# A change to a kernel

A Trainium2 kernel in raw Bass. Each change is traced through the code before it is run; then its result is given, and at the end why.

## The inputs

From the reference program:

~~~python
D_MODEL = 1024
BATCH = 1
SEQ = 256
DEPTH = 2
POOL_WINDOWS = (2, 4, 8, 16)
N_POOL_GROUPS = len(POOL_WINDOWS)
POOL_WIDTH = D_MODEL // 2
POOL_GROUP = POOL_WIDTH // N_POOL_GROUPS
RET_HEADS = 4
RET_QK_DIM = 64
RET_V_DIM = 128
RET_WIDTH = RET_HEADS * RET_V_DIM
RET_CHUNK = 128
ROPE_BASE = 10000.0
AB_SPLITS = (POOL_WIDTH,
             POOL_WIDTH + RET_HEADS * RET_QK_DIM,
             POOL_WIDTH + 2 * RET_HEADS * RET_QK_DIM,
             POOL_WIDTH + 2 * RET_HEADS * RET_QK_DIM + RET_WIDTH)
AB_IN = POOL_WIDTH + 2 * RET_HEADS * RET_QK_DIM + 2 * RET_WIDTH
AB_OUT_IN = POOL_WIDTH + RET_WIDTH
HGRN_HEADS = 8
HGRN_EXPAND = 128
HGRN_FDIM = HGRN_HEADS * HGRN_EXPAND
HGRN_V_DIM = D_MODEL // HGRN_HEADS
HGRN_CHUNK = 32
C_SPLITS = (HGRN_FDIM, 2 * HGRN_FDIM, 2 * HGRN_FDIM + D_MODEL)
C_IN = 2 * HGRN_FDIM + 2 * D_MODEL
PEER_HEADS = 8
PEER_NKEYS = 128
PEER_EXPERTS = PEER_NKEYS * PEER_NKEYS
PEER_KEY_DIM = 256
PEER_HALF = PEER_KEY_DIM // 2
def setup_inputs(seed=0):
    out = dict(first_inputs(seed))
    for name, value in second_inputs(seed + 1).items():
        if name != "x":
            out[name + "_2"] = value
    return out
def setup_inputs(seed=0):
    import zlib
    import numpy as np
    out = dict(_drawn_inputs(seed))
    spreads = {}
    factors = {'pool_scale': 3.306, 'ret_norm_g': 3.698, 'hgrn_norm_g': 4.118}
    for name, (base, spread) in spreads.items():
        noise = np.random.default_rng([zlib.crc32(name.encode()), seed]).standard_normal(out[name].shape)
        drawn = base * np.exp(spread * noise) if base else spread * noise
        out[name] = jnp.asarray(drawn.astype(out[name].dtype))
    for name, factor in factors.items():
        out[name] = (out[name] * factor).astype(out[name].dtype)
    return out
~~~

## The kernel

This version passes the check below. Parts that the changes do not touch are left out, as marked.

~~~python
from contextlib import ExitStack
import numpy as np
import concourse.bass as bass
from concourse import mybir
F32 = mybir.dt.float32
F32R = mybir.dt.float32r
BF16 = mybir.dt.bfloat16
FP16 = mybir.dt.float16
U32 = mybir.dt.uint32
ALU = mybir.AluOpType
ACT = mybir.ActivationFunctionType
AX = mybir.AxisListType.X
P = 128
D = 1024
DC = D // P
T = 256
NT = T // P
META = 16
TM = T + META
SLOTS = 3
# ... lines 21 to 23 left out
KEYS = 128
TOPK = 16
EARLY = KEYS // 2
# ... lines 27 to 32 left out
GATE_UNIT = 2.0 ** 15
GB = 16
HALF = GB // 2
PER = GB // 4
BATCHES = T // GB
# ... lines 38 to 43 stand in the diff
RH = 4
CH = 8
CCH = 32
SG, SR, SP_ = 4, 6, 64
SH = SG * SR
SW = SH * SP_
DN_ALPHA = 4.0 ** 0.25
LN_EPS = 1e-5
RMS_EPS = 1e-6
STREAM = [("ab_in", 8, "col"), ("ab_wide", 8, "wide"), ("ab_out", 8, "row"),
          ("wq0", HP, "col"), ("u0", KEYS, "col"), ("v0", KEYS, "row"),
          ("c_in", 16, "col"), ("c_wide", 8, "wide"), ("c_gate", 8, "col"), ("c_out", 8, "row"),
          ("wq1", HP, "col"), ("u1", KEYS, "col"), ("v1", KEYS, "row"),
          ("s_in", 21, "col"), ("s_gate", 12, "wide"), ("s_conv", 12, "col"), ("s_out", 16, "row"),
          ("wq2", HP, "col"), ("u2", KEYS, "col"), ("v2", KEYS, "row")]
PARTS_OF = {"ab": ("in", "wide", "out"), "c": ("in", "wide", "gate", "out"), "s": ("in", "gate", "conv", "out")}
RMS_AFTER = ("s", "peer2")
BUSY = {"ab": (0, 0, 12), "peer0": (0, 0, 0), "c": (0, 0, 0), "peer1": (0, 0, 0), "s": (0, 0, 0), "peer2": (12, 6, 6)}
STAGES = ("ab", "peer0", "c", "peer1", "s", "peer2")
STAGE_OF = {f"{x}_{part}": x for x in ("ab", "c", "s") for part in ("in", "wide", "gate", "conv", "out")} | {
    f"{x}{n}": f"peer{n}" for x in ("wq", "u", "v") for n in range(3)}
class Slab:
    def __init__(self, base, turn=None):
        self.base, self.turn = base, turn
    def __add__(self, n):
        return Slab(self.base + n, self.turn)
    def __sub__(self, n):
        return Slab(self.base - n, self.turn)
    @property
    def slot(self):
        return self.base % SLOTS
    def index(self, less=0):
        n = self.base - less
        return n if self.turn is None else self.turn * SLOTS + n
    def round(self, times=1, more=0):
        n = (self.base // SLOTS) * times + more
        return n if self.turn is None else self.turn * times + n
class Batch:
    def __init__(self, base, turn=None):
        self.base, self.turn = base, turn
    def index(self):
        return self.base if self.turn is None else self.turn * TURN + self.base
    def slab(self, first, n):
        at = first + self.base * PER + n
        return Slab(at) if self.turn is None else Slab(at, self.turn * (TURN * PER // SLOTS))
class Steps:
    def __init__(self, eng, sem):
        self.eng, self.sem, self.n = eng, sem, 0
# ... lines 92 to 99 stand in the diff
        self.stages = stages
        self.first, self.kind, self.cols_before, self.rows_before = {}, [], [0], [0]
        self.count = {}
        for name, n, kind in STREAM:
            if STAGE_OF[name] not in stages:
                continue
            self.count[name] = n
# ... lines 107 to 117 left out
        def sem(name):
            self.sem_names.append(name)
            return ctx.enter_context(nc.semaphore(name))
# ... lines 121 to 126 left out
        self.big = sb("work", [P, KEYS * T])
        self.c_hi = [sb(f"c_hi{i}", [P, T], F32R) for i in range(SLOTS)]
        self.c_lo = [sb(f"c_lo{i}", [P, T], F32R) for i in range(SLOTS)]
# ... lines 130 to 142 left out
        self.small = sb("small", [P, 128])
        self.col = [ps(f"col{i}", [P, 512]) for i in range(SLOTS)]
        self.misc = ps("misc", [P, 512])
        self.acc = [ps(f"acc{i}", [P, 512]) for i in range(4)]
# ... lines 147 to 149 left out
        self.used = sem("slab_used")
# ... lines 151 to 154 left out
        self.h_saved = sem("h_saved")
        self.h_back = sem("h_loaded_back")
        self.param = [sem(f"norm_param{i}_loaded") for i in range(3)]
        self.dve_step = sem("dve_step")
# ... lines 159 to 164 stand in the diff
        self.xhi = sem("x_hi_ready")
        self.x_ready = sem("x_ready")
        self.rms_in = sem("rms_input_ready")
        self.meta_ready = sem("meta_normed")
        self.var = sem("variance_ready")
        self.sq = sem("squares_ready")
        self.std = sem("std_ready")
# ... lines 172 to 206 left out
    def rows(self, s, more=0):
        n = self.rows_before[s.base] + more
        return n if s.turn is None else s.turn * SLOTS + n
# ... lines 210 to 222 left out
class Waits:
    def __init__(self, eng):
        self.eng, self.seen = eng, {}
    def next(self, sem, n=1):
        self.skip(sem, n)
        self.eng.wait_ge(sem, self.seen[sem.name])
    def skip(self, sem, n):
        self.seen[sem.name] = self.seen.get(sem.name, 0) + n
    def count(self, sem):
        return self.seen.get(sem.name, 0)
G_AT = (0, 2 * D, 4 * D)
NORMED = 6 * D
# ... lines 235 to 243 left out
def view(t, at, *shape, p=P):
    n = int(np.prod(shape))
    v = t[0:p, at:at + n]
    if len(shape) == 1:
        return v
    names = "abcd"[:len(shape)]
    sizes = dict(zip(names[1:], shape[1:], strict=True))
    return v.rearrange(f"p ({' '.join(names)}) -> p {' '.join(names)}", **sizes)
class Lay:
    def __init__(self, k, at, end=KEYS * T):
        self.k, self.at, self.end = k, at, end
# ... lines 255 to 262 left out
def sync_program(k, sp):
    w = Waits(sp)
    def put(name, s, n):
        if s.turn is not None or s.base >= SLOTS:
            sp.wait_ge(k.lo[s.slot], s.round())
        src = k.d[name][:, n, :] if name[0] == "v" else k.d[name][n, :, :]
        sp.dma_start(k.ring[s.slot][:, :], src).then_inc(k.load[s.slot], 16)
    def stream(name, at=0, to=None):
        first = k.first[name]
        to = k.count[name] if to is None else to
# ... lines 273 to 280 left out
    def row(name, dst, i, sem):
        src = k.d[name][i:i + 1, :]
        sp.dma_start(dst, src.to_broadcast([P, src.shape[1]])).then_inc(sem, 16)
    def load(dst, name, i):
        sp.dma_start(dst, k.d[name]).then_inc(k.mload[i], 16)
    def params(stage, between=lambda: None):
        def one_row(src, dst, sem):
            row(*src[:1], dst, src[1], sem)
# ... lines 289 to 292 left out
        def norm(slot, gain, bias=None):
# ... lines 294 to 326 left out
    def peer(n):
        layer = int(k.stages[n][4])
        wq, at = f"wq{layer}", SLOTS + 1
        quarters = [(t, half) for t in range(NT) for half in range(2)]
        stream(wq, SLOTS if n == 0 else 0, at)
        if n:
            sp.wait_ge(k.h_part, k.parts_before(f"peer{layer}"))
# ... lines 334 to 339 left out
        at = 0
        for t, half in quarters:
# ... lines 342 to 346 left out
        values, at = f"v{layer}", EARLY + 6
# ... lines 348 to 356 left out
        for t, half in quarters:
# ... lines 358 to 366 left out
    sp.dma_start(view(k.big, JUNK, P), k.d["iota"]).then_inc(k.iota, 16)
# ... lines 368 to 385 left out
    for t in range(NT):
        src = view(k.big, NORMED + t * D, D) if k.stages[-1] in ("s", "peer2") else k.h[:, t, :]
        for half in range(2):
            cut = slice(half * 512, (half + 1) * 512)
            sp.wait_ge(k.h_part, 4 * len(k.stages) - 3 + 2 * t + half)
            sp.dma_start(k.out[t * P:(t + 1) * P, cut], src[:, cut]).then_inc(k.stored, 16)
    sp.wait_ge(k.stored, 32 * NT)
def split_rest(k, eng, s):
    eng.wait_ge(k.hi[s.slot], s.round(1, 1))
    eng.tensor_tensor(k.w_lo[s.slot][:, :], k.ring[s.slot][:, :], k.w_hi[s.slot][:, :].bitcast(F32),
                      ALU.subtract).then_inc(k.lo[s.slot], 1)
def gpsimd_program(k, pool):
# ... lines 398 to 407 left out
    def peer(layer):
# ... lines 409 to 424 left out
class Tensor:
# ... lines 426 to 438 left out
    def features(self, s, n=T, fresh=False, at=0, bank=None):
        k = self.k
        bank = k.col[s.slot] if bank is None else bank
# ... lines 442 to 450 left out
        ins.then_inc(k.used, 1)
# ... lines 452 to 464 left out
    def wide(self, s, c, banks, at=0):
        k = self.k
        self.slab_ready(s)
        for t in range(NT):
            cut = slice(at + t * P, at + (t + 1) * P)
            for half in range(2):
                n = slice(half * 512, (half + 1) * 512)
# ... lines 472 to 486 stand in the diff
        ones = k.ident[:, :].bitcast(BF16)
        for _ in range(n):
# ... lines 489 to 497 stand in the diff
            self.w.next(k.rms_in, 2)
            self.keep_busy(12)
    def transpose_x(self, src, meta, parts, busy, normed):
        k, pe = self.k, self.pe
        if meta is not None:
# ... lines 503 to 507 left out
        if normed:
            self.while_normed(meta is not None)
        for t in range(NT):
            self.keep_busy(busy[t])
            for half in range(2):
                if parts:
                    pe.wait_ge(k.h_part, parts - 4 + 2 * t + half + 1)
                for c in range(4):
                    ins = pe.transpose(k.acc[t * 2 + half][:, c * P:(c + 1) * P],
                                       src[t][:, (4 * half + c) * P:(4 * half + c + 1) * P], k.ident[:, :])
                ins.then_inc(k.xt, 1)
        self.keep_busy(busy[NT])
    def peer(self, layer):
        k, pe, w = self.k, self.pe, self.w
        first = k.first[f"wq{layer}"]
# ... lines 523 to 547 left out
        first = late
# ... lines 549 to 558 left out
        def gates(b, late, wait=True):
# ... lines 560 to 570 left out
        def gate_pass(late, slab):
            def batch(b, wait=True, to=PER):
                gates(b, late, wait)
                for n in range(to):
                    slab(b, n)
            batch(Batch(0), wait=False)
            with pe.Fori(0, TURNS - 1) as i:
                for n in range(1, 1 + TURN):
                    batch(Batch(n, i))
            for n in range(BATCHES - TURN, BATCHES):
                batch(Batch(n), to=PER - 1 if late and n == BATCHES - 1 else PER)
        gate_pass(False, lambda b, n: self.features(b.slab(first + EARLY, n)))
        values = k.first[f"v{layer}"]
        pe.wait_ge(k.g_used, k.gates_before(layer, 1))
        self.row_slab(Slab(values), start=True)
        pe.wait_ge(k.evac, k.cols_before[values])
# ... lines 587 to 604 stand in the diff
            return self.split_matmuls(k.acc[t * 2 + half][:, :], (k.c_hi[slot][:, cut], k.c_lo[slot][:, cut]),
                                      (k.w_hi[slot][:, cols], k.w_lo[slot][:, cols]), False, n == last,
                                      skip_group_check=True)
        for n in (last - 1, last):
            pe.wait_ge(k.coef[n % SLOTS], k.rows_in_slot(Slab(n), 1))
            self.slab_ready(Slab(n))
            for half in range(2):
# ... lines 612 to 624 stand in the diff
    pe.wait_ge(k.xload, 16 * NT)
    for name in k.stages:
        if name == "s" or k.after_s(name):
            src = [view(k.big, NORMED + t * D, D) for t in range(NT)]
        else:
            src = [k.h[:, t, :] for t in range(NT)]
        meta = view(k.big, NORMED + 2 * D, D, p=META) if name == "s" else None
        e.transpose_x(src, meta, k.parts_before(name), BUSY[name], name in ("peer0", "c", "peer1", "s"))
# ... lines 633 to 635 left out
        if name[:4] == "peer":
            e.peer(int(name[4]))
        else:
            MIXERS[name](k).tensor(e)
class Scalar:
# ... lines 641 to 643 left out
        self.own = Steps(act, k.act_step)
    def split_lead(self, s):
        k, act = self.k, self.act
        if s.turn is None and s.base >= k.total:
            return
        if s.turn is not None or s.base >= SLOTS:
            act.wait_ge(k.used, s.index(SLOTS - 1))
        act.wait_ge(k.load[s.slot], s.round(16, 16))
        act.activation(k.w_hi[s.slot][:, :], k.ring[s.slot][:, :], ACT.Copy).then_inc(k.hi[s.slot], 1)
    def column(self, s, dst, func=ACT.Copy, n=T, src=None, lead=True):
        k, act = self.k, self.act
        act.wait_ge(k.used, s.index(-1))
        src = k.col[s.slot][:, 0:n] if src is None else src(k.col[s.slot])
        act.activation(dst, src, func).then_inc(k.evac, 1)
        if lead:
            self.split_lead(s + self.AHEAD)
    def leads(self, first, count):
        for n in range(count):
            self.split_lead(Slab(first + n + self.AHEAD))
    def wide(self, last, parts, sem):
        k, act = self.k, self.act
        act.wait_ge(k.used, last + 1)
        for bank, dst, func in parts:
            act.activation(dst, bank[:, :], func).then_inc(sem, 1)
    def lead_meta(self):
        k = self.k
        self.w.next(k.xt)
        self.act.activation(k.x_hi[:, :, 0:META], k.misc[:, 0:DC * META].rearrange("p (c t) -> p c t", c=DC),
                            ACT.Copy).then_inc(k.xhi, 1)
    def lead_x(self, tiles, at=0, halves=(0, 1)):
        k, act, w = self.k, self.act, self.w
        for t in tiles:
            for half in halves:
                w.next(k.xt)
                act.activation(k.x_hi[:, 4 * half:4 * half + 4, at + t * P:at + (t + 1) * P],
                               k.acc[t * 2 + half][:, :].rearrange("p (c t) -> p c t", c=4), ACT.Copy)\
                   .then_inc(k.xhi, 1)
    def std(self, src, dst, bias=0.0):
# ... lines 682 to 687 stand in the diff
        for half in range(2):
            self.square(k.acc[t * 2 + half][:, :], 2 * t + half, bias=k.small[:, 20 + t:21 + t])
    def tile_std(self, t, bias=0.0):
        self.std(self.k.small[:, 4 + t:5 + t], self.k.small[:, 8 + t:9 + t], bias)
    def square(self, src, n, bias=0.0):
        k, act, rows, cols = self.k, self.act, src.shape[0], src.shape[1]
        if self.w.count(k.sq):
            act.wait_ge(k.sq, self.w.count(k.sq))
        act.activation(view(k.big, JUNK, cols, p=rows), src, ACT.Square, bias=bias, accum_out=k.small[0:rows, 40 + n:41 + n])\
           .then_inc(k.sq, 1)
        self.w.skip(k.sq, 1)
    def tile_squares(self, t):
        k = self.k
        for half in range(2):
# ... lines 702 to 707 stand in the diff
        act.activation(k.small[:, 46:47], k.small[:, 47:48], ACT.Sqrt)
        if after == ("s",):
            self.w.next(k.meta, 16)
            self.square(MixS(k).meta, 2 * NT)
            self.tile_std(NT)
# ... lines 713 to 719 stand in the diff
                self.lead_x([1])
# ... lines 721 to 742 stand in the diff
            self.lead_x(range(NT), at=META)
    def peer(self, layer):
        k, act, w = self.k, self.act, self.w
        first = k.first[f"wq{layer}"]
        q = view(k.big, QT, HP, T)
        scores = view(k.big, SCORES, NT, HP * KEYS)
        def evacuate(quad):
            for t in range(NT):
                w.next(k.s_full)
                act.activation(scores[:, t, quad * 512:(quad + 1) * 512], k.acc[(2 * quad + t) % 4][:, :], ACT.Copy)\
# ... lines 753 to 757 left out
        first = k.first[f"u{layer}"]
        act_of = view(k.big, 0, KEYS, T)
# ... lines 760 to 775 left out
        act.activation(k.neg_i1[:, :], k.misc[:, 0:T], ACT.Copy, scale=-1.0).then_inc(k.i1_ready, 1)
        w.next(k.i1_ready)
        at = EARLY + (KEYS - EARLY) % UNROLL
# ... lines 779 to 784 left out
        def coef_lead(s):
            act.wait_ge(k.used, s.index(SLOTS - 1))
            act.activation(k.c_hi[s.slot][:, :], act_of[:, s.index(values), :], ACT.Copy).then_inc(k.coef_h, 1)
# ... lines 788 to 825 left out
        at = values + EARLY + SLOTS
# ... lines 827 to 833 left out
class Route:
    def __init__(self, k):
# ... lines 836 to 843 left out
        self.half = lay(HEADS, TOPK).bitcast(U32)
        self.half_b = lay(SELS).bitcast(BF16).rearrange("p (n two) -> p n two", two=2)
        self.sums = [lay(HEADS) for _ in range(NT)]
class Vector:
    def __init__(self, k, dve):
        self.k, self.dve, self.w = k, dve, Waits(dve)
        self.own = Steps(dve, k.dve_step)
        self.peer_ends = [k.first[f"v{n}"] for n in range(3) if f"v{n}" in k.first]
# ... lines 852 to 856 left out
    def rest_x(self, at=0, lead=None):
        k, dve, w = self.k, self.dve, self.w
        before = w.count(k.xhi)
        for half in range(2):
            for t in range(NT):
                dve.wait_ge(k.xhi, before + (3 if half == 0 and t else 2 * t + half + 1))
                cut = (slice(None), slice(4 * half, 4 * half + 4), slice(at + t * P, at + (t + 1) * P))
                dve.tensor_tensor(k.x_lo[cut], k.acc[t * 2 + half][:, :].rearrange("p (c t) -> p c t", c=4),
                                  k.x_hi[cut].bitcast(F32), ALU.subtract).then_inc(k.x_ready, 1)
# ... lines 866 to 886 stand in the diff
        self.own.do(dve.reciprocal(k.small[:, 12 + t:13 + t], k.small[:, 8 + t:9 + t]))
# ... lines 888 to 954 stand in the diff
        if t < NT:
            self.w.next(k.sq, 2)
            own.do(dve.tensor_tensor(sums, sums, k.small[:, 41 + 2 * t:42 + 2 * t], ALU.add))
            own.join()
# ... lines 959 to 973 stand in the diff
        k = self.k
        self.mean_square(NT)
        self.inverse_std(NT)
        self.w.next(k.param[2], 16)
        self.dve.scalar_tensor_tensor(view(k.big, NORMED + NT * D, D, p=META), MixS(k).meta,
                                      k.small[0:META, 12 + NT:13 + NT], view(k.big, G_AT[2], D)[0:META, :],
                                      ALU.mult, ALU.mult).then_inc(k.meta_ready, 1)
    def coef_early(self, src, s):
        k, dve = self.k, self.dve
        dve.tensor_copy(k.c_hi[s.slot][:, :], src).then_inc(k.coef_h, 1)
        self.coef_rest(src, s)
    def coef(self, src, s):
        k, dve = self.k, self.dve
        dve.wait_ge(k.used, s.index(SLOTS - 1))
        dve.tensor_copy(k.c_hi[s.slot][:, :], src).then_inc(k.coef_h, 1)
        dve.wait_ge(k.coef_h, k.rows(s, 1))
        dve.tensor_tensor(k.c_lo[s.slot][:, :], src, k.c_hi[s.slot][:, :].bitcast(F32),
                          ALU.subtract).then_inc(k.coef[s.slot], 1)
    def coef_rest(self, src, s):
# ... lines 993 to 997 left out
        dve, own = self.dve, self.own
# ... lines 999 to 1014 left out
        k, dve, own = self.k, self.dve, self.own
# ... lines 1016 to 1035 left out
        for half, dst in enumerate((r.i1[t], r.i2[t])):
# ... lines 1037 to 1052 left out
    def peer(self, layer):
        k, dve, w, own = self.k, self.dve, self.w, self.own
# ... lines 1055 to 1083 left out
        def compare_i2(b, late, wait=True):
# ... lines 1085 to 1091 left out
        def compare_i1(b, late):
            count = HALF if late else GB
# ... lines 1094 to 1121 left out
        compare_i2(Batch(0), 0, wait=k.gates_before(layer, 0) > 0)
# ... lines 1123 to 1126 left out
        first = k.first[f"v{layer}"]
        def early(n, i=None):
            b = Batch(n, i)
            after, pas = (Batch(n + 1, i), 0) if n + 1 < BATCHES else (Batch(0), 1)
# ... lines 1131 to 1145 left out
        def value(s):
            split_rest(k, dve, s)
            self.coef_rest(experts[:, s.index(first), :], s)
        def late(n, i=None):
            b = Batch(n, i)
            weigh(b, 1)
            value(b.slab(first, 3))
# ... lines 1153 to 1155 left out
            value(b.slab(first, 4))
            if n + 1 < BATCHES:
                gated(Batch(n + 1, i), 1)
            value(b.slab(first, 5))
# ... lines 1160 to 1170 stand in the diff
    e.own.join()
    e.own.do(dve.memset(k.small[:, 49:50], LN_EPS))
    dve.wait_ge(k.iota, 16)
    e.own.do(dve.tensor_copy(k.iota_b[:, :], view(k.big, JUNK, P)))
    dve.wait_ge(k.xload, 16 * NT)
    for name in k.stages:
        e.rest_x(META if name == "s" else 0, lead=Slab(0) if name == k.stages[0] else None)
        if name[:4] == "peer":
            e.peer(int(name[4]))
            last = k.first[f"v{name[4]}"] + KEYS - 1
        else:
            MIXERS[name](k).vector(e)
            last = k.first[f"{name}_out"] + k.count[f"{name}_out"] - 1
        if name in RMS_AFTER:
            e.finish_rms(name, last)
        else:
            before_s = name == "peer1"
            if before_s:
                e.norm_meta()
            e.layer_norm({"ab": 0, "c": 2}.get(name, 1), last, before_s)
def scalar_program(k, act):
# ... lines 1192 to 1200 left out
    for name in k.stages:
        if name[:4] == "peer":
            e.peer(int(name[4]))
            end = k.first[f"v{name[4]}"] + KEYS
        else:
            MIXERS[name](k).scalar(e)
            end = k.first[f"{name}_out"] + k.count[f"{name}_out"]
# ... lines 1208 to 1210 left out
class MixAB:
    HALF = 32
    PAD = 16
# ... lines 1214 to 1221 left out
        self.count = lay(POOLG, T)
# ... lines 1223 to 1225 left out
        self.gain = lay(RH * P)
# ... lines 1227 to 1238 left out
        self.var, self.std, self.inv = lay(NT * RH), lay(NT * RH), lay(NT * RH)
# ... lines 1240 to 1243 left out
        first = k.first["ab_in"]
# ... lines 1245 to 1294 left out
        first = k.first["ab_in"]
# ... lines 1296 to 1315 left out
    def vector(self, e):
        k, dve, w, own = self.k, e.dve, e.w, e.own
        m = k.m
        first = k.first["ab_in"]
# ... lines 1320 to 1326 left out
        end = self.PAD + T
        for j in range(POOLG):
            for g in range(j, POOLG):
                at = self.PAD - (2 ** (g + 1) - 2 ** (j + 1))
                src = self.u if j == 0 else self.win[(j - 1) % 2]
# ... lines 1332 to 1343 left out
        for n, (half, table) in enumerate(((0, self.cos), (1, self.sin), (1, self.cos), (0, self.sin))):
# ... lines 1345 to 1349 left out
        dve.tensor_tensor(self.rot[1], self.prod[2], self.prod[3], ALU.add).then_inc(m["rope_ready"], 1)
# ... lines 1351 to 1376 left out
        dve.tensor_scalar(self.var, self.mean_var[:, :, 1], LN_EPS, None, ALU.add).then_inc(k.var, 1)
        e.coef(self.y[:, SLOTS, :], Slab(out + SLOTS))
        w.next(k.std)
        own.do(dve.reciprocal(self.inv, self.std))
        own.join()
        for pair in range(2):
# ... lines 1383 to 1388 left out
            cut = slice(2 * pair * P, 2 * (pair + 1) * P)
            for t in range(NT):
                dve.tensor_tensor(self.o[:, t, cut], self.out[t][:, cut], self.g[:, t, cut], ALU.mult)\
                   .then_inc(m["ret_y"], 1)
        for n in range(SLOTS + 1, 8):
# ... lines 1394 to 1399 stand in the diff
    OUT_AHEAD = 0
    def __init__(self, k):
        self.k = k
        gate = k.first["c_gate"]
# ... lines 1404 to 1408 left out
        self.gain = lay(CH)
# ... lines 1410 to 1426 left out
        self.msq, self.var, self.std, self.inv = (lay(NT * CH) for _ in range(4))
# ... lines 1428 to 1447 left out
        first = k.first["c_in"]
# ... lines 1449 to 1536 left out
    def scalar(self, e):
        k, act, w = self.k, e.act, e.w
        m = k.m
        first = k.first["c_in"]
# ... lines 1541 to 1545 left out
        def exp(dst, half, ready, scale=1.0):
            act.activation(dst[:, halves[half], :], self.b[:, halves[half], :], ACT.Exp, scale=scale)\
               .then_inc(m[ready], 1)
# ... lines 1549 to 1579 left out
        def squares(group):
            t, half = self.GROUPS[group]
            w.next(m["c_out"])
            for h in range(4 * half, 4 * half + 4):
                n = t * CH + h
                ins = act.activation(self.y[:, t, h * P:(h + 1) * P], self.block(k.acc, t, h), ACT.Square,
                                     accum_out=self.msq[:, n:n + 1])
            ins.then_inc(m["c_msq"], 1)
        def std(t):
# ... lines 1589 to 1607 left out
    def vector(self, e):
        k, dve, w, own = self.k, e.dve, e.w, e.own
        m = k.m
        before = k.cols_before[k.first["c_in"]]
# ... lines 1612 to 1627 left out
        for half in halves:
# ... lines 1629 to 1636 left out
        last = self.b_last.rearrange("p h n -> p (h n)")
# ... lines 1638 to 1715 left out
        def states(group):
# ... lines 1717 to 1719 left out
            for n, bank in zip(self.chunks(t), self.outer_banks(t), strict=True):
                if step:
                    dve.wait_ge(m["c_state"], step)
                for h in range(half * 4, half * 4 + 4):
                    new = bank[:, h % 4 * P:(h % 4 + 1) * P]
                    if n:
                        ins = dve.scalar_tensor_tensor(self.state[n][:, h, :], self.state[n - 1][:, h, :],
                                                       decay[:, h, n:n + 1], new, ALU.mult, ALU.add)
# ... lines 1728 to 1737 left out
        for n in range(8):
            if n % 2 == 0:
                w.next(m["c_yT"])
            dve.wait_ge(k.evac, k.cols_before[gate + n + 1])
            yT = self.y_bank(n)[:, n % 2 * T:(n % 2 + 1) * T]
# ... lines 1743 to 1748 stand in the diff
    TAPS, SC_TAPS = 4, 3
    SC = 4
    UNIT = 3
    UNITS = SH // UNIT
# ... lines 1753 to 1777 left out
        self.after = lay(P)
        self.dt_bias, self.a_log, self.d_skip = lay(SH), lay(SH), lay(SH)
        self.gain = lay(self.XS)
# ... lines 1781 to 1789 left out
        self.sums = lay(3, NT + 1, SH)
        self.t = [lay(NT + 1, SH) for _ in range(5)]
        self.msq, self.var, self.std, self.inv = (lay(NT * SG) for _ in range(4))
# ... lines 1793 to 1808 left out
    def rows(self):
        return ((self.dt_bias, "dt_bias"), (self.a_log, "a_log"), (self.d_skip, "d_skip"))
# ... lines 1811 to 1816 left out
    def tensor(self, e):
        k, pe, w = self.k, e.pe, e.w
        m = k.m
        first = k.first["s_in"]
        before = k.cols_before[first]
# ... lines 1822 to 1834 left out
        def gate_slab(s, j):
# ... lines 1836 to 1849 left out
            ins.then_inc(k.used, 1)
# ... lines 1851 to 1972 left out
    def scalar(self, e):
        k, act, w = self.k, e.act, e.w
        m = k.m
        first = k.first["s_in"]
        before = k.cols_before[first]
        last = self.TAPS - 1
# ... lines 1979 to 1986 left out
        def last_tap(n):
            act.wait_ge(k.used, first + n + 1)
            if n > SLOTS:
                act.wait_ge(m["s_silu"], n - SLOTS)
            act.activation(self.conv[n % SLOTS], k.col[(first + n) % SLOTS][:, 0:TM], ACT.Copy,
                           scale=self.conv_w[:, n - 1, last:last + 1]).then_inc(m["s_tap"], 1)
        def gate(q):
            for t, bank in enumerate(self.gate_banks(first)):
                if t == 0:
                    w.next(m["s_z"])
                else:
                    act.wait_ge(k.used, first + self.INS + 4 * q + 4)
                act.activation(self.z[:, t, q * 512:(q + 1) * 512], bank[:, :], ACT.Copy).then_inc(m["s_zc"], 1)
        def squares(t):
            w.next(m["s_gated"])
            for g in range(SG):
                ins = act.activation(self.x[:, t, self.group(g)], self.y[:, t, self.group(g)], ACT.Square,
                                     accum_out=self.msq[:, t * SG + g:t * SG + g + 1])
            ins.then_inc(m["s_msq"], 1)
        w.next(k.mload[2], 16 * self.LOADS)
        for n in range(self.SLABS):
# ... lines 2008 to 2011 left out
            if n == 3:
                w.next(m["s_dtb"])
                act.activation(self.a_log, self.a_log, ACT.Exp).then_inc(m["s_exps"], 1)
                act.activation(self.t[1], self.t[0], ACT.Exp, scale=-1.0).then_inc(m["s_exps"], 1)
# ... lines 2016 to 2018 left out
            if n == 9:
                w.next(m["s_diff"])
                act.activation(self.sums, self.sums, ACT.Exp).then_inc(m["s_exp2"], 1)
            if n == 8:
                for b, t in enumerate((0, self.M)):
                    w.next(m["s_btokT"])
                    _, rows = self.tile(t)
                    act.activation(self.btok[0:rows, b, :], self.pair[b][0:rows, :], ACT.Copy).then_inc(m["s_btok"], 1)
# ... lines 2027 to 2049 left out
        for g in range(SG):
            for t in range(NT):
                at = t * SG + g
                ins = act.activation(self.y[:, t, self.group(g)], self.y[:, t, self.group(g)], ACT.Copy,
                                     scale=self.inv[:, at:at + 1])
# ... lines 2055 to 2060 left out
    def per_head(self, s, rows=P):
        return s.unsqueeze(2).to_broadcast([rows, s.shape[1], SP_])
    def vector(self, e):
        k, dve, w, own = self.k, e.dve, e.w, e.own
        m = k.m
        out = k.first["s_out"]
        first = k.first["s_in"]
        before = k.cols_before[first]
# ... lines 2069 to 2075 left out
        def conv(n):
            w.next(m["s_tap"])
            out, col, last = self.conv[n % SLOTS], k.col[(first + n) % SLOTS], self.TAPS - 1
# ... lines 2079 to 2107 left out
        def states(g):
# ... lines 2109 to 2115 left out
            dve.tensor_tensor(self.state[:, 1, cut], self.state[:, 1, cut], psum[1], ALU.add).then_inc(m["s_state"], 1)
# ... lines 2117 to 2135 left out
        def decays(j):
# ... lines 2137 to 2140 left out
            after = self.seg[j % 2][:, self.UNIT * P:]
# ... lines 2142 to 2154 left out
        def add_group(n):
# ... lines 2156 to 2161 left out
            dve.tensor_tensor(y, y, k.misc[:, 0:self.GW], ALU.add).then_inc(m["s_ysum"], 1)
        def short_copy(g):
            at = first + self.GATED + 3 * g
            dve.wait_ge(k.used, at + 1)
            dve.tensor_copy(self.sc_c, k.col[at % SLOTS][:, 0:self.SC_N]).then_inc(k.evac, 1)
        def short_conv(g):
            at = first + self.GATED + 3 * g + 1
            x, y = k.col[at % SLOTS][:, 0:self.SC_N], self.sc_y[:, g, :]
            dve.wait_ge(k.used, at + 1)
# ... lines 2171 to 2180 left out
        def short_gate(g):
            at = first + self.GATED + 3 * g + 2
            dve.wait_ge(k.used, at + 1)
# ... lines 2184 to 2194 left out
        for n in range(self.SLABS + 2):
# ... lines 2196 to 2205 left out
            if n == 4:
# ... lines 2207 to 2209 left out
                dve.tensor_scalar(self.t[2], z, 1.0, None, ALU.add).then_inc(m["s_w"], 1)
# ... lines 2211 to 2265 left out
            if n == self.SILU + 4:
                w.next(m["s_msq"], NT)
                dve.tensor_scalar(self.var, self.msq, 1.0 / self.GW, RMS_EPS, ALU.mult, ALU.add).then_inc(k.var, 1)
# ... lines 2269 to 2271 left out
            if n == 0:
                dve.wait_ge(k.used, first + 1)
                dve.tensor_copy(self.dt_rows[0:SH, :], k.col[first % SLOTS][0:SH, 0:TM]).then_inc(k.evac, 1)
            elif n < self.INS:
                conv(n)
            if n == 10:
                w.next(m["s_exp2"])
                own.do(dve.tensor_tensor(self.dt_decay, self.dt, self.sums[:, 2, :, :], ALU.mult))
                own.join()
            if n == self.SLABS:
                w.next(k.std)
                dve.reciprocal(self.inv, self.std).then_inc(k.rms_in, 1)
                w.skip(k.rms_in, 1)
        dve.wait_ge(k.evac, k.cols_before[out])
        e.coef(self.sc_y[:, SLOTS, :], Slab(out + SLOTS))
        for i in range(self.XS):
            s, yT = Slab(out + self.SC + i), self.banks[i // 2 % 4][:, i % 2 * T:(i % 2 + 1) * T]
            gain = self.gain[:, i:i + 1]
            if i % 2 == 0:
                w.next(m["s_yT"])
            dve.wait_ge(k.used, s.index(SLOTS - 1))
            dve.tensor_scalar(k.c_hi[s.slot][:, :], yT, gain, None, ALU.mult).then_inc(k.coef_h, 1)
# ... lines 2294 to 2299 stand in the diff
        k = Kernel(nc, ctx, dram, out, stages)
        block = ctx.enter_context(nc.Block())
        @block.sync
        def _(sp):
# ... lines 2304 to 2319 left out
def arrange(inputs):
# ... lines 2321 to 2323 left out
    half = [np.concatenate([np.arange(at + h * 64 + lo, at + h * 64 + lo + 32) for h in range(RH)])
            for lo in (0, 32) for at in (512, 768)]
# ... lines 2326 to 2353 left out
    count = np.arange(1, T + 1)
# ... lines 2355 to 2399 left out
~~~

## The check

Each version is built for the chip and then run in the instruction-level simulator with its race detector on. The run must end, and the outputs must be finite and agree with the reference within bounds. A version can fail by a data race, a semaphore race, a deadlock, NaN or inf, wrong values, a read of memory that it has not written, or a refusal by the build. The simulator fills memory that was never written with NaN and refuses most reads of bytes that still belong to an earlier tile. The race detector takes semaphore waits and drains, with what follows from them, as order. Queue order serves between TensorE's matmuls and transposes, except in the row-tile case below; on another engine it does not order a compute instruction's write after an earlier compute instruction's read, whatever the distance. It also counts as data races, when nothing orders them, two engines on one PSUM bank and 32-partition quadrant, reads included; two matmuls from different row tiles of one tiling mode into one bank and quadrant; and two Pool instructions in which different Q7 cores both read or both write the same 16 partitions, the cores being counted from each operand's start partition. A wait on an engine's compute instruction covers its earlier compute instructions. Most reads of SBUF or PSUM bytes last written under another tensor's name are refused, padding included.

## Change 1, to the kernel above

~~~diff
--- before.py
+++ after.py
@@ -38,6 +38,8 @@
 TURN = 3
 TURNS = BATCHES // TURN
 VREST = KEYS - EARLY
+ADDS = 2 * NT
+TAIL = ADDS + 2
 assert BATCHES * PER == EARLY and BATCHES == TURN * TURNS + 1 and TURN * PER % SLOTS == 0
 assert EXP_AT % UNROLL == 0 and (VREST - SLOTS) % SLOTS == 1
 POOLG = 4
@@ -92,8 +94,8 @@
     def do(self, ins):
         ins.then_inc(self.sem, 1)
         self.n += 1
-    def join(self):
-        self.eng.wait_ge(self.sem, self.n)
+    def join(self, n=None):
+        self.eng.wait_ge(self.sem, self.n if n is None else n)
 class Kernel:
     def __init__(self, nc, ctx, dram, out, stages):
         self.nc, self.d, self.out = nc, dram, out
@@ -159,6 +161,9 @@
         self.act_step = sem("act_step")
         self.h_part = sem("h_part_ready")
         self.tile_full = sem("tile_summed_in_psum")
+        self.bank_done = sem("slab_added_to_bank")
+        self.resid = sem("residual_in_bank")
+        self.sums = sem("row_sums_ready")
         self.half_done = sem("half_of_slab_done")
         self.mean = sem("mean_ready")
         self.xt = sem("x_transposed")
@@ -472,15 +477,20 @@
                 ins = self.split_matmuls(banks[t * 2 + half][:, :], (k.x_hi[:, c, cut], k.x_lo[:, c, cut]),
                                          (k.w_hi[s.slot][:, n], k.w_lo[s.slot][:, n]), c == 0, c == DC - 1)
         ins.then_inc(k.used, 1)
-    def rows(self, s, y_hi, y_lo, start, stop):
+    def rows(self, s, y_hi, y_lo, start, stop, mark=None):
         k = self.k
         self.slab_ready(s)
         for t in range(NT):
             for half in range(2):
+                bank = t * 2 + half
+                if mark and bank == mark - 1:
+                    self.w.next(k.resid)
                 cut, n = slice(t * P, (t + 1) * P), slice(half * 512, (half + 1) * 512)
                 ins = self.split_matmuls(k.acc[t * 2 + half][:, :], (y_hi[:, cut], y_lo[:, cut]),
                                          (k.w_hi[s.slot][:, n], k.w_lo[s.slot][:, n]), start, stop,
                                          skip_group_check=True)
+                if bank == mark and bank < ADDS - 1:
+                    ins.then_inc(k.bank_done, 1)
         ins.then_inc(k.used, 1)
     def keep_busy(self, n):
         k = self.k
@@ -489,9 +499,9 @@
             self.pe.matmul(k.col[2][:, 0:2 * P], ones[:, 0:P], ones, start=True, stop=True)
     def while_normed(self, before_s):
         k = self.k
-        self.keep_busy(8 if before_s else 12)
+        self.keep_busy(6 if before_s else 8)
         self.w.next(k.mean, 2)
-        self.keep_busy(16 if before_s else 20)
+        self.keep_busy(8)
         if before_s:
             self.w.next(k.rms_in)
             self.keep_busy(14)
@@ -587,18 +597,19 @@
         gate_pass(True, lambda b, n: self.row_slab(b.slab(values + 1, n)))
         first = values
         self.row_slab(Slab(first + EARLY))
-        with pe.Fori(0, VREST // SLOTS - 1) as i:
+        with pe.Fori(0, VREST // SLOTS - 2) as i:
             for p in range(SLOTS):
                 self.row_slab(Slab(first + EARLY + 1 + p, i))
         self.row_tail(first + KEYS)
-    def row_slab(self, s, start=False, stop=False):
+    def row_slab(self, s, start=False, stop=False, mark=None):
         k = self.k
         self.pe.wait_ge(k.coef[s.slot], k.rows_in_slot(s, 1))
-        self.rows(s, k.c_hi[s.slot], k.c_lo[s.slot], start, stop)
-    def row_tail(self, end):
+        self.rows(s, k.c_hi[s.slot], k.c_lo[s.slot], start, stop, mark)
+    def row_tail(self, end, begun=0):
         k, pe = self.k, self.pe
         last = end - 1
-        self.row_slab(Slab(end - SLOTS))
+        for bank in range(begun, ADDS):
+            self.row_slab(Slab(end - TAIL + bank), mark=bank)
         def part(n, t, half):
             slot = n % SLOTS
             cut, cols = slice(t * P, (t + 1) * P), slice(half * 512, (half + 1) * 512)
@@ -612,13 +623,16 @@
                 ins = part(n, 0, half)
         ins.then_inc(k.tile_full, 1)
         for half in range(2):
+            if half:
+                self.w.next(k.resid)
             part(last - 1, 1, half).then_inc(*((k.used, 1) if half else (k.half_done, 1)))
             part(last, 1, half).then_inc(*((k.used, 1) if half else (k.tile_full, 1)))
     def row_stage(self, name, count, at=0, to=None):
-        for n in range(at, count - SLOTS if to is None else to):
-            self.row_slab(Slab(self.k.first[name] + n), n == 0)
+        for n in range(at, count - TAIL if to is None else to):
+            mark = n - (count - TAIL)
+            self.row_slab(Slab(self.k.first[name] + n), n == 0, mark=mark if mark >= 0 else None)
         if to is None:
-            self.row_tail(self.k.first[name] + count)
+            self.row_tail(self.k.first[name] + count, max(0, at - (count - TAIL)))
 def tensor_program(k, pe):
     e = Tensor(k, pe)
     pe.wait_ge(k.const, 16)
@@ -682,6 +696,12 @@
         k, act = self.k, self.act
         self.w.next(k.var)
         act.activation(dst, src, ACT.Sqrt, bias=bias).then_inc(k.std, 1)
+    def row_sum(self, t, half):
+        k, n = self.k, 2 * t + half
+        if half == 0:
+            self.w.next(k.tile_full)
+        self.act.activation(view(k.big, NORMED + n * 512, 512), k.acc[n][:, :], ACT.Copy,
+                            accum_out=k.small[:, 16 + n:17 + n]).then_inc(k.sums, 1)
     def centred_squares(self, t):
         k = self.k
         self.w.next(k.mean)
@@ -702,6 +722,15 @@
             self.w.next(k.rms_in)
             self.square(k.h[:, t, half * 512:(half + 1) * 512], 2 * t + half)
         self.tile_std(t)
+    def summed_squares(self, t, last):
+        k = self.k
+        for half in range(2):
+            if half == 0:
+                self.w.next(k.tile_full)
+            elif t:
+                self.act.wait_ge(k.used, last + 1)
+            self.square(k.acc[t * 2 + half][:, :], 2 * t + half)
+        self.tile_std(t)
     def finish(self, name, end):
         k, act = self.k, self.act
         after = k.stages[k.stages.index(name) + 1:][:1]
@@ -713,7 +742,7 @@
         self.split_lead(Slab(end))
         if name in RMS_AFTER:
             for t in range(NT):
-                self.tile_squares(t)
+                self.summed_squares(t, end - 1)
             if after:
                 self.lead_x([0])
                 self.split_lead(Slab(end + 1))
@@ -721,22 +750,25 @@
                 self.split_lead(Slab(end + 2))
             return
         eps = k.small[:, 49:50]
+        self.row_sum(0, 0)
+        self.row_sum(0, 1)
+        self.centred_squares(0)
+        self.tile_std(0, eps)
+        self.row_sum(1, 0)
+        act.wait_ge(k.used, end)
+        self.row_sum(1, 1)
         if after != ("s",):
-            for t in range(NT):
-                self.centred_squares(t)
-            for t in range(NT):
-                self.tile_std(t, eps)
+            self.centred_squares(1)
+            self.tile_std(1, eps)
             self.split_lead(Slab(end + 1))
             self.lead_x([0])
             self.lead_x([1])
             self.split_lead(Slab(end + 2))
         else:
-            for t in range(NT):
-                self.centred_squares(t)
-                if t:
-                    self.tile_std(0, eps)
-                self.split_lead(Slab(end + 1 + t))
+            self.centred_squares(1)
             self.tile_std(1, eps)
+            for n in range(1, SLOTS):
+                self.split_lead(Slab(end + n))
             self.lead_meta()
             for t in range(NT):
                 self.tile_squares(t)
@@ -866,21 +898,17 @@
                 if lead is not None and half == 0 and t == NT - 1:
                     split_rest(k, dve, lead)
         w.skip(k.xhi, 4)
-    def add_residual(self, t, half, last, alpha, sums=False, saved=False):
-        k, dve, own = self.k, self.dve, self.own
-        if last - KEYS + 1 in self.peer_ends and t == half == 0:
+    def residual(self, bank, last, alpha):
+        k, dve = self.k, self.dve
+        if last - KEYS + 1 in self.peer_ends and bank == 0:
             self.w.next(k.h_back, 64)
-        if half == 0:
-            self.w.next(k.tile_full)
-        elif t:
-            dve.wait_ge(k.used, last + 1)
-        acc, h = k.acc[t * 2 + half][:, :], k.h[:, t, half * 512:(half + 1) * 512]
-        ins = dve.scalar_tensor_tensor(h if saved else acc, h, alpha, acc, ALU.mult, ALU.add,
-                                       accum_out=k.small[:, 16 + 2 * t + half:17 + 2 * t + half] if sums else None)
-        if saved:
-            ins.then_inc(k.rms_in, 1)
+        if bank < ADDS - 1:
+            self.w.next(k.bank_done)
         else:
-            own.do(ins)
+            dve.wait_ge(k.used, last - 1)
+        t, half = divmod(bank, 2)
+        acc, h = k.acc[bank][:, :], k.h[:, t, half * 512:(half + 1) * 512]
+        dve.scalar_tensor_tensor(acc, h, alpha, acc, ALU.mult, ALU.add).then_inc(k.resid, 1)
     def inverse_std(self, t):
         k, dve = self.k, self.dve
         self.w.next(k.std)
@@ -888,67 +916,77 @@
         self.own.join()
     def layer_norm(self, slot, last, rms_next):
         k, dve, own = self.k, self.dve, self.own
+        w = self.w
         gain, bias = view(k.big, G_AT[slot], D), view(k.big, G_AT[slot] + D, D)
-        means = self.w.count(k.mean)
-        def residual(t, half):
-            self.add_residual(t, half, last, DN_ALPHA, sums=True)
+        own.join()
         def minus_mean(t):
-            own.join()
+            w.next(k.sums, 2 if t == 0 else 2)
             dve.tensor_scalar(k.small[:, 20 + t:21 + t], k.small[:, 16 + 2 * t:17 + 2 * t],
                               k.small[:, 17 + 2 * t:18 + 2 * t], -1.0 / D, ALU.add, ALU.mult).then_inc(k.mean, 1)
-            self.w.skip(k.mean, 1)
         def centre(t, half):
-            self.w.next(k.sq)
-            dve.wait_ge(k.mean, means + t + 1)
-            acc = k.acc[t * 2 + half][:, :]
-            own.do(dve.scalar_tensor_tensor(acc, acc, k.small[:, 20 + t:21 + t], gain[:, half * 512:(half + 1) * 512],
-                                            ALU.add, ALU.mult))
+            if half == 0:
+                w.next(k.mean)
+            cut = slice(half * 512, (half + 1) * 512)
+            own.do(dve.scalar_tensor_tensor(k.h[:, t, cut], k.acc[t * 2 + half][:, :], k.small[:, 20 + t:21 + t],
+                                            gain[:, cut], ALU.add, ALU.mult))
+            return own.n
         def variance(t):
+            w.next(k.sq, 2)
             dve.tensor_scalar(k.small[:, 4 + t:5 + t], k.small[:, 40 + 2 * t:41 + 2 * t],
                               k.small[:, 41 + 2 * t:42 + 2 * t], 1.0 / D, ALU.add, ALU.mult).then_inc(k.var, 1)
-        def scale(t, half):
-            cut, acc = slice(half * 512, (half + 1) * 512), k.acc[t * 2 + half][:, :]
-            dve.scalar_tensor_tensor(k.h[:, t, cut], acc, k.small[:, 12 + t:13 + t], bias[:, cut], ALU.mult, ALU.add)\
-               .then_inc(k.rms_in if rms_next else k.h_part, 1)
-        residual(0, 0)
-        residual(0, 1)
+        def inverse(t):
+            w.next(k.std)
+            own.do(dve.reciprocal(k.small[:, 12 + t:13 + t], k.small[:, 8 + t:9 + t]))
+            return own.n
+        def scale(t, half, after):
+            cut = slice(half * 512, (half + 1) * 512)
+            own.join(after)
+            dve.scalar_tensor_tensor(k.h[:, t, cut], k.h[:, t, cut], k.small[:, 12 + t:13 + t], bias[:, cut],
+                                     ALU.mult, ALU.add).then_inc(k.rms_in if rms_next else k.h_part, 1)
         minus_mean(0)
-        residual(1, 0)
-        self.w.next(k.param[slot], 32)
+        w.skip(k.tile_full, 2)
+        w.next(k.param[slot], 32)
         centre(0, 0)
-        residual(1, 1)
-        minus_mean(1)
         centre(0, 1)
         variance(0)
+        ready = inverse(0)
+        scale(0, 0, ready)
+        minus_mean(1)
+        scale(0, 1, ready)
         centre(1, 0)
         centre(1, 1)
         variance(1)
-        own.join()
-        self.inverse_std(0)
-        scale(0, 0)
-        scale(0, 1)
-        self.inverse_std(1)
-        scale(1, 0)
+        ready = inverse(1)
+        scale(1, 0, ready)
         if rms_next:
             self.mean_square(0)
-            scale(1, 1)
+            scale(1, 1, ready)
             self.rms_norm(0, 2)
             self.mean_square(1)
             self.rest_meta()
             self.rms_norm(1, 2)
         else:
-            scale(1, 1)
-            self.w.skip(k.h_part, 4)
+            scale(1, 1, ready)
+            w.skip(k.h_part, 4)
     def finish_rms(self, name, last):
+        k, dve, own = self.k, self.dve, self.own
         slot = 0 if name == "s" else 1
-        for t in range(NT):
-            for half in range(2):
-                if t and half:
+        if name == "s":
+            for t in range(NT):
+                for half in range(2):
+                    if half == 0:
+                        self.w.next(k.tile_full)
+                    elif t:
+                        dve.wait_ge(k.used, last + 1)
+                    own.do(dve.tensor_copy(k.h[:, t, half * 512:(half + 1) * 512], k.acc[t * 2 + half][:, :]))
+                if t == 0:
                     self.mean_square(0)
-                self.add_residual(t, half, last, 1.0, saved=True)
-        self.rms_norm(0, slot)
+        else:
+            self.w.skip(k.tile_full, 2)
+            self.mean_square(0)
+        self.rms_norm(0, slot, summed=True)
         self.mean_square(1)
-        self.rms_norm(1, slot)
+        self.rms_norm(1, slot, summed=True)
     def mean_square(self, t):
         k, dve, own = self.k, self.dve, self.own
         sums = k.small[:, 40 + 2 * t:41 + 2 * t]
@@ -959,15 +997,17 @@
         else:
             self.w.next(k.sq)
         dve.tensor_scalar(k.small[:, 4 + t:5 + t], sums, 1.0 / D, RMS_EPS, ALU.mult, ALU.add).then_inc(k.var, 1)
-    def rms_norm(self, t, slot):
+    def rms_norm(self, t, slot, summed=False):
         k, dve = self.k, self.dve
         self.inverse_std(t)
         if t == 0 and slot < 2:
             self.w.next(k.param[slot], 16)
         for half in range(2):
             cut = slice(half * 512, (half + 1) * 512)
-            self.w.next(k.rms_in)
-            dve.scalar_tensor_tensor(view(k.big, NORMED + t * D + half * 512, 512), k.h[:, t, cut],
+            if not summed:
+                self.w.next(k.rms_in)
+            src = k.acc[t * 2 + half][:, :] if summed else k.h[:, t, cut]
+            dve.scalar_tensor_tensor(view(k.big, NORMED + t * D + half * 512, 512), src,
                                      k.small[:, 12 + t:13 + t], view(k.big, G_AT[slot], D)[:, cut],
                                      ALU.mult, ALU.mult).then_inc(k.h_part, 1)
     def norm_meta(self):
@@ -1160,11 +1200,13 @@
             value(b.slab(first, 6))
         gate_pass(late)
         at = first + EARLY + SLOTS
-        with dve.Fori(0, (VREST - SLOTS) // SLOTS) as i:
+        with dve.Fori(0, (VREST - SLOTS - ADDS) // SLOTS) as i:
             for p in range(SLOTS):
                 value(Slab(at + p, i))
-        for n in range(KEYS - (VREST - SLOTS) % SLOTS, KEYS):
-            value(Slab(first + n))
+        alpha = 1.0 if f"peer{layer}" in RMS_AFTER else DN_ALPHA
+        for bank in range(ADDS):
+            value(Slab(first + KEYS - ADDS + bank))
+            self.residual(bank, first + KEYS - 1, alpha)
 def vector_program(k, dve):
     e = Vector(k, dve)
     e.own.do(dve.memset(k.small[:, :], 1.0))
@@ -1394,6 +1436,8 @@
             if n % 2 == 0:
                 w.next(m["y_ready"])
             e.coef(self.y[:, n, :], Slab(out + n))
+            if n >= 8 - ADDS:
+                e.residual(n - (8 - ADDS), out + 7, DN_ALPHA)
 class MixC:
     CONSTS = 4
     PER_TILE = P // CCH
@@ -1743,6 +1787,8 @@
             own.do(dve.scalar_tensor_tensor(yT, yT, self.gain[:, n:n + 1], self.g[:, n, :], ALU.mult, ALU.mult))
             own.join()
             e.coef(yT, Slab(out + n))
+            if n >= 8 - ADDS:
+                e.residual(n - (8 - ADDS), out + 7, DN_ALPHA)
 class MixS:
     XS = SW // P
     CONVS = XS + 2 * SG
@@ -2294,6 +2340,8 @@
             dve.wait_ge(k.coef_h, k.rows(s, 1))
             dve.scalar_tensor_tensor(k.c_lo[s.slot][:, :], yT, gain, k.c_hi[s.slot][:, :].bitcast(F32),
                                      ALU.mult, ALU.subtract).then_inc(k.coef[s.slot], 1)
+            if i >= self.XS - ADDS:
+                e.residual(i - (self.XS - ADDS), out + 15, 1.0)
 MIXERS = {"ab": MixAB, "c": MixC, "s": MixS}
 def build(nc, dram, out, stages):
     with ExitStack() as ctx:
~~~

### Trace

1. The hunks, in order.
- Constants: `ADDS` = 4, `TAIL` = 6.
- `Steps.join(n)`: waits for a given count.
- New semaphores `bank_done`, `resid`, `sums`.
- `rows(mark)`: waits on `resid` before bank `mark - 1`, increments `bank_done` after bank `mark`.
- `while_normed`: shorter `keep_busy` counts.
- Tensor `peer`: one loop trip fewer; `row_tail` runs four marked slabs.
- `row_tail`: `resid` wait before bank 3; `row_stage` passes marks.
- Scalar `row_sum`: reads `acc[n]`, writes `big` at `NORMED`, `small[:, 16+n]`, increments `sums`.
- Scalar `summed_squares`: squares `acc` directly.
- Scalar `finish`: new order of sums, squares, `tile_std`.
- Vector `residual` replaces `add_residual`: writes `acc[bank]` in mid-group.
- Vector `layer_norm`: `centre` reads `acc`, writes `k.h`; `variance` takes the `sq` wait.
- `finish_rms`, `rms_norm(summed)`: read `acc` directly.
- Vector `peer` and the three mixers call `residual` four times.

2. Do the slab counts still match? VREST = 64. Tensor: slab 64, then `Fori(0, 21 - 2)` = 19 trips of 3, slabs 65 to 121, then marked slabs 128 - 6 + bank = 122 to 125, then 126 and 127 in `part`. Vector: from 67, (64 - 3 - 4) // 3 = 19 trips, slabs 67 to 123, then 124 to 127. Both cover every slab once. For `ab_out` (count 8, `at` = 0): slabs 0 and 1 unmarked, 2 to 5 marked 0 to 3, so the `start` slab precedes any residual. The `at` and `to` of the mixers' `row_stage` calls are left out.

3. Can the `bank_done`/`resid` handshake lock? With `end` = E: slab E-6 (mark 0) increments `bank_done` after bank 0 and, since `mark` is 0, waits for no `resid`. Slab E-5 waits `resid` 1 before bank 0, increments `bank_done` after bank 1. E-4 waits `resid` 2 before bank 1; E-3 waits `resid` 3 before bank 2, and bank 3 only increments `used`. `part` waits `resid` 4 before `part(last - 1, 1, 1)`. Vector: coefficient of E-4, residual 0, E-3, residual 1, E-2, residual 2, E-1, residual 3. Coefficient E-4 needs `used` ≥ E-4-2 = E-6, slab E-7 done. Coefficient E-3 needs E-6 done, which needs no residual. E-2 needs E-5 done, which needs residual 0, already issued. E-1 needs E-4 done, which needs residual 1. Residual 3 waits `used` ≥ `last - 1` = E-2, slab E-3 done, which needs residual 2. No cycle. Three `bank_done` and four `resid` increments meet three and four waits per stage.

4. Does `residual` meet TensorE on its bank? Residual b runs after slab E-6+b finished bank b, and the next matmul into bank b waits on `resid`. For bank 3 the next writers are the two `part(.., 1, 1)` calls behind the fourth wait. The Trainium skill, "PSUM — Partial Sum Buffer", states that VectorE writes leave the written-bits alone, so the later `start=False` matmuls add onto the residual. The sum acc + alpha·h is the same as before.

5. Layer norm of stage `ab`, tile 0, ScalarE. `row_sum(0, 0)` waits `tile_full` 1, reads `acc[0]`; `row_sum(0, 1)` reads `acc[1]`; `sums` reaches 2. Vector `minus_mean(0)` waits `sums` 2 and increments `mean` to 1. `centred_squares(0)` does `self.w.next(k.mean)` and then runs `self.square(k.acc[t * 2 + half][:, :], ...)` on `acc[0]`, then on `acc[1]`, all 128 partitions, incrementing `sq` after each.

6. Same tile, VectorE. After `minus_mean(0)`: `w.skip(k.tile_full, 2)`, `w.next(k.param[slot], 32)`, then `centre(0, 0)`. Its only wait is `w.next(k.mean)`, the same value 1 that releases ScalarE. It then reads `k.acc[t * 2 + half][:, :]`, bank `acc[0]`. Is anything between this read and ScalarE's square of `acc[0]`? The old `centre` began with `self.w.next(k.sq)`; that line is removed, and the `sq` wait now stands in `variance(0)`, `w.next(k.sq, 2)`, after both `centre` calls. `param` is a DMA semaphore and says nothing of ScalarE's square of `acc[0]`. In the other direction `square` waits only on earlier `sq` values, and `centre` increments `dve_step`, on which ScalarE does not wait in `finish`. So both engines read `acc[0]` once `mean` reaches 1, unordered, and likewise `acc[1]` in `centre(0, 1)`.

7. Are two reads harmless? The Trainium skill, "PSUM — Partial Sum Buffer", reports that a ScalarE read with a VectorE read on one bank and quadrant raises the collision error and returns wrong data, and the check counts such a pair as a data race, reads included. No wait orders the pair on any schedule. Tile 1 repeats it: `centre(1, 0)` and `centred_squares(1)` both start at `mean` 2 on `acc[2]`.

8. Is a fault met earlier? `minus_mean` passes two `[P, 1]` fp32 scalars slots as before. `accum_out` on an activation is used by `square`; whether the builder takes it with `ACT.Copy`, the Trainium skill does not say beyond that the accumulator output works for any function. `row_sum` writes `big` at `NORMED` (6144 to 8191); what the mixer layouts keep there is left out. Those writes follow `tile_full`, hence all coefficient reads through `k.coef`. `small[:, 16:20]` was last written by Vector's `memset`, which precedes the residuals that TensorE waited on.

9. Semaphore counts in `layer_norm`. `mean`: two increments, two `w.next` on Vector, two on Scalar, two in `while_normed`. `sq`: four increments, 2 + 2 waited. `std`: `inverse(t)` waits once per tile. `scale` joins at `ready`, which covers both `centre` writes of `k.h`. Scalar waits `var` 1 before `row_sum(1, 0)`; `variance(0)` needs only tile 0 squares, so this closes without a cycle. `row_sum(1, 1)` waits `used` ≥ `end`, the last matmul into `acc[3]`.

10. Later places. In `finish_rms` for `s`, `tensor_copy` of `acc[0]` waits `tile_full`, as does `summed_squares(0)`: a second unordered ScalarE and VectorE pair on one bank, met five stages later. `keep_busy` changes only trip counts into `col[2]`. `rms_norm(summed=True)` reads `acc` after `inverse_std`, hence after the squares.

11. Weighing. The handshake of steps 3 and 4 closes and the counts agree. The first fault is the pair of steps 6 and 7: `centre(0, 0)` against `centred_squares(0)` on `acc[0]` in the first layer norm, unordered on every schedule. The pair of step 10 ranks second. A refusal at build is not shown by any printed line. The run should stop on a PSUM bank conflict, a data race.

Verdict before the run: it fails with a data race (chance of passing: 3 in 100).

### Result

The version failed with a data race.

~~~text
PsumBankConflict: PSUM bank conflict (core 0): Activation READ(acc0) and the earlier DVE READ(acc0) both use PSUM bank 4, partitions 0-31, and nothing orders them: the earlier instruction is DVE instruction #99 and engine Activation is only synchronized with DVE instructions through #98.
Prior Instruction I-17690 : DVE TensorScalarPtr wait:S[mean_ready]>=1 out=[dt.float32@h_tok_set:[[2048, 128], [1, 512]]] in=[dt.float32@acc0_set:[[512, 128], [1, 512]], dt.float32@small_set+20:[[128, 128], [1, 1]], dt.float32@work_set:[[32768, 128], [1, 512]]] op0=AluOpType.add reverse0=False op1=AluOpType.mult reverse1=False apply_transpose=False is_tensor_scalar_addr=False is_scalar_tensor_tensor=True is_tensor_tensor_scan=False negate_second_output=False  update:S[dve_step]++1
Current Instruction I-1574 : ACT Activation wait:S[mean_ready]>=1 out=[dt.float32@work_set+9216:[[32768, 128], [1, 512]], dt.float32@small_set+40:[[128, 128], [1, 1]]] in=[dt.float32@acc0_set:[[512, 128], [1, 512]], dt.float32@small_set+20:[[128, 128], [1, 1]], 1, 0] func=ActivationFunctionType.Square  update:S[squares_ready]++1
~~~

## Trying a fix

Steps 6 and 7 found this: the message's DVE READ(acc0), instruction #99, is `centre(0, 0)`, and its ACT Square is `centred_squares(0)`, both behind `mean_ready` 1. A repair must restore one `sq` wait per bank. Step 10's `tensor_copy` in `finish_rms` needs the same order.

~~~diff
--- before.py
+++ after.py
@@ -927,4 +927,5 @@
             if half == 0:
                 w.next(k.mean)
+            w.next(k.sq)
             cut = slice(half * 512, (half + 1) * 512)
             own.do(dve.scalar_tensor_tensor(k.h[:, t, cut], k.acc[t * 2 + half][:, :], k.small[:, 20 + t:21 + t],
@@ -932,5 +933,4 @@
             return own.n
         def variance(t):
-            w.next(k.sq, 2)
             dve.tensor_scalar(k.small[:, 4 + t:5 + t], k.small[:, 40 + 2 * t:41 + 2 * t],
                               k.small[:, 41 + 2 * t:42 + 2 * t], 1.0 / D, ALU.add, ALU.mult).then_inc(k.var, 1)
@@ -979,4 +979,5 @@
                     elif t:
                         dve.wait_ge(k.used, last + 1)
+                    dve.wait_ge(k.sq, self.w.count(k.sq) + half + 1)
                     own.do(dve.tensor_copy(k.h[:, t, half * 512:(half + 1) * 512], k.acc[t * 2 + half][:, :]))
                 if t == 0:
~~~

Each VectorE read of a bank now follows ScalarE's square of it. `sq` is still waited four times per layer norm, and in `finish_rms` `mean_square(0)` moves the count by two before tile 1. ScalarE's squares wait on nothing that VectorE issues later, so no cycle appears. The risk left is a second fault in omitted lines: the use of `NORMED` that `row_sum` overwrites, or the mixers' slab order against `resid`. Chance of passing: 77 in 100.

The patched version passed the check.

The pass confirms that one `sq` wait per bank orders both pairs for the check; the patched version was not run on a chip, and no run tested the `finish_rms` line alone. It cures the fault and gives up the reads' overlap. In `finish_rms` for `s`, `rms_norm(0)` now also follows tile 1's squares. "`sq` is still waited four times per layer norm" is false before `s`: two `mean_square` calls make it eight. "A repair must restore one `sq` wait per bank" is too strict: one wait for both of a tile's squares before its first `centre` would order the reads too.

## Why change 1 failed

The rule comes from the check, and the Trainium skill, "PSUM — Partial Sum Buffer", agrees: two engines on one bank and quadrant at once collide, reads included. Until the change, the `sq` wait at the head of `centre` protected these reads. On a chip, if the two reads overlapped in time, the run would end with status 1004 and the colliding readers would get mostly wrong data.

The trace in hindsight. Step 6 decided it: it found the moved `sq` wait and one `mean` value releasing both readers; step 7 gave the rule.

Step 10 is false in "met five stages later": `s` is index 4 of `STAGES` and `ab` index 0, so it is four stages later. The pair that it names there was not reached in the failing run, and the patched version orders it.

The counts of steps 2 and 3 recount correctly. Step 9 is false before `s` in "`sq`: four increments, 2 + 2 waited": there the two `mean_square` calls in `layer_norm` wait for four more, of ScalarE's `tile_squares`, so the count is eight. The totals still meet.

Step 2 rested on left-out `at` and `to` arguments, step 8 on left-out layouts at `NORMED` and on the builder taking `accum_out` with `ACT.Copy`. The build accepted it, and the patched version leaves `row_sum` and the `bank_done`/`resid` handshake alone and passes, which settles those doubts for the check only.

To carry over. When a change moves or merges a semaphore wait that stood before a PSUM access, as when an in-place write becomes a plain read, check every PSUM bank that two engines use: each pair on one bank and quadrant, two reads included, still needs an order that follows from waits or drains, and release by the same semaphore value is not one.
